# A change to a kernel

A Trainium2 kernel in Tile. Each change is traced through the code before it is run; then its result is given, and at the end why.

## The inputs

From the reference program:

~~~python
D_MODEL = 1024
BATCH = 1
SEQ = 1024
DEPTH = 2
SC_GROUPS = 8
SC_WIDTH = 512
SC_WIDTH_CONV = 3
CF_GROUPS = 8
CF_WIDTH = 512
CF_WIDTH_CONV = 31
EV_IN = 3 * SC_WIDTH + 2 * CF_WIDTH
EV_OUT_IN = SC_WIDTH + CF_WIDTH
LRU_HEADS = 8
LRU_WIDTH = 512
LRU_BLOCK = LRU_WIDTH // LRU_HEADS
LRU_CONV = 4
LRU_C = 8.0
DIL_PATTERNS = ((128, 1), (512, 4), (2048, 16))
N_DIL_GROUPS = len(DIL_PATTERNS)
DIL_HEADS = 4
DIL_HEAD_DIM = 64
DIL_OUT = DIL_HEADS * DIL_HEAD_DIM
DIL_QKV = N_DIL_GROUPS * DIL_OUT
ATTN_BLOCK = 128
OD_IN = 2 * LRU_WIDTH + 3 * DIL_QKV
OD_OUT_IN = LRU_WIDTH + DIL_OUT
D_FF = 2816
FFN_CONV = 3
N_EVEN = (DEPTH + 1) // 2
N_ODD = DEPTH // 2
EPS = 1e-6
kernel_name = "hybrid_conv_lru_dilated_trunk"
_drawn_inputs = setup_inputs
def setup_inputs(seed: int = 0) -> dict:
    key = jax.random.key(seed)
    ks = iter(jax.random.split(key, 40))
    f32 = jnp.float32
    def nrm(shape, fan_in):
        return jax.random.normal(next(ks), shape, f32) * (fan_in ** -0.5)
    def gain(shape):
        return 1.0 + 0.05 * jax.random.normal(next(ks), shape, f32)
    def bias(shape):
        return 0.01 * jax.random.normal(next(ks), shape, f32)
    u = jax.random.uniform(next(ks), (N_ODD, LRU_WIDTH), f32, minval=0.9, maxval=0.999)
    a0 = u ** (1.0 / LRU_C)
    lam = jnp.log(a0) - jnp.log1p(-a0)
    return {
        "x": jax.random.normal(next(ks), (BATCH, SEQ, D_MODEL), f32),
        "mix_norm_g": gain((DEPTH, D_MODEL)),
        "ffn_norm_g": gain((DEPTH, D_MODEL)),
        "ev_w_in": nrm((N_EVEN, D_MODEL, EV_IN), D_MODEL),
        "ev_sc_conv_w": nrm((N_EVEN, SC_WIDTH_CONV, SC_WIDTH), SC_WIDTH_CONV),
        "ev_cf_conv_w": nrm((N_EVEN, CF_WIDTH_CONV, CF_WIDTH), CF_WIDTH_CONV),
        "ev_cf_conv_b": bias((N_EVEN, CF_WIDTH)),
        "ev_cf_ln_g": gain((N_EVEN, CF_WIDTH)),
        "ev_cf_ln_b": bias((N_EVEN, CF_WIDTH)),
        "ev_w_out": nrm((N_EVEN, EV_OUT_IN, D_MODEL), EV_OUT_IN),
        "od_w_in": nrm((N_ODD, D_MODEL, OD_IN), D_MODEL),
        "od_lru_conv_w": nrm((N_ODD, LRU_CONV, LRU_WIDTH), LRU_CONV),
        "od_lru_conv_b": bias((N_ODD, LRU_WIDTH)),
        "od_lru_wa": nrm((N_ODD, LRU_HEADS, LRU_BLOCK, LRU_BLOCK), LRU_BLOCK),
        "od_lru_ba": bias((N_ODD, LRU_WIDTH)),
        "od_lru_wx": nrm((N_ODD, LRU_HEADS, LRU_BLOCK, LRU_BLOCK), LRU_BLOCK),
        "od_lru_bx": bias((N_ODD, LRU_WIDTH)),
        "od_lru_lam": lam,
        "od_q_norm_g": gain((N_ODD, DIL_HEAD_DIM)),
        "od_k_norm_g": gain((N_ODD, DIL_HEAD_DIM)),
        "od_w_out": nrm((N_ODD, OD_OUT_IN, D_MODEL), OD_OUT_IN),
        "ffn_w_gate": nrm((DEPTH, D_MODEL, D_FF), D_MODEL),
        "ffn_w_up": nrm((DEPTH, D_MODEL, D_FF), D_MODEL),
        "ffn_conv_w": nrm((DEPTH, FFN_CONV, D_FF), FFN_CONV),
        "ffn_conv_b": bias((DEPTH, D_FF)),
        "ffn_w_down": nrm((DEPTH, D_FF, D_MODEL), D_FF),
    }
def setup_inputs(seed=0):
    import zlib
    import numpy as np
    out = dict(_drawn_inputs(seed))
    spreads = {}
    factors = {'ev_cf_conv_b': 4.472,
     'ev_cf_ln_b': 8.0,
     'od_lru_conv_b': 2.811,
     'od_lru_ba': 64.0,
     'od_lru_bx': 55.104,
     'od_q_norm_g': 8.0,
     'od_k_norm_g': 8.0,
     'ffn_conv_b': 8.0}
    for name, (base, spread) in spreads.items():
        noise = np.random.default_rng([zlib.crc32(name.encode()), seed]).standard_normal(out[name].shape)
        drawn = base * np.exp(spread * noise) if base else spread * noise
        out[name] = __import__('jax').numpy.asarray(drawn.astype(out[name].dtype))
    for name, factor in factors.items():
        out[name] = (out[name] * factor).astype(out[name].dtype)
    return out
~~~

## The kernel

This version passes the check below. Parts that the changes do not touch are left out, as marked.

~~~python
import math
from contextlib import ExitStack
import numpy as np
import concourse.bass as bass
import concourse.tile as tile
from concourse import mybir
from concourse._compat import with_exitstack
F32 = mybir.dt.float32
F32R = mybir.dt.float32r
AF = mybir.ActivationFunctionType
ALU = mybir.AluOpType
AX = mybir.AxisListType
P = 128
# ... lines 14 to 16 left out
KD = D // P
EPS = 1e-6
NEG = -1.0e30
DFF = 2816
NF = DFF // P
# ... lines 22 to 35 left out
U_F = (28, 28 + 66 + 26 + 6)
U_LRU = 28 + 66
U_QKV = U_LRU + 8
U_ODOUT = U_QKV + 18
NU = U_F[1] + 66
@with_exitstack
def trunk(ctx, tc, x, wpk, par, wgate, masks, ident, out):
    nc = tc.nc
    cpool = ctx.enter_context(tc.tile_pool(name="cpool", bufs=1))
    hpool = ctx.enter_context(tc.tile_pool(name="hpool", bufs=8))
    xpool = ctx.enter_context(tc.tile_pool(name="xpool", bufs=4))
    npool = ctx.enter_context(tc.tile_pool(name="npool", bufs=1))
    wpool = ctx.enter_context(tc.tile_pool(name="wpool", bufs=4))
    rpool = ctx.enter_context(tc.tile_pool(name="rpool", bufs=2))
    dpool = ctx.enter_context(tc.tile_pool(name="dpool", bufs=1, space=bass.MemoryType.DRAM))
    uid = [0]
    def nm(s):
        uid[0] += 1
        return f"{s}_{uid[0]}"
    def h_tile():
        return hpool.tile([P, 4, 512], F32R, tag="hT", name=nm("hT"))
    def g_tile(dt=F32):
        return E["g"].tile([P, 1024], dt, tag="g", name=nm("g"))
    def x_tile(a=4, b=512):
        return xpool.tile([P, a, b], F32, tag="x", name=nm("x"))
    class X:
        def __init__(self):
            self.t = [x_tile() for _ in range(2)]
        def c(self, c, n=1):
            a = self.t[c // 4]
            return a[:, c % 4, :] if n == 1 else a[:, c % 4:c % 4 + n, :]
    E = {}
    def e_tile(dt=F32):
        return E["e"].tile([P, 1024], dt, tag="e", name=nm("e"))
    def mm_tile():
        return E["mm"].tile([P, 1024], F32, tag="mm", name=nm("mm"))
    def tr_tile(shape):
        return E["tr"](shape)
    def open_g(st):
        E["g"] = st.enter_context(tc.tile_pool(name=nm("gp"), bufs=8, reuse_waits="tile"))
    def open_e(st):
        E["e"] = st.enter_context(tc.tile_pool(name=nm("ep"), bufs=7, reuse_waits="tile"))
        E["t"] = lambda: e_tile()[:, 0:512]
    def t_tile():
        return E["t"]()
    def open_side(st):
        for key, bufs in (("hy", 2), ("tp", 6)):
            E[key] = st.enter_context(tc.tile_pool(name=nm(key + "p"), bufs=bufs, side="right", reuse_waits="tile"))
        E["t"] = lambda: E["tp"].tile([P, 512], F32, tag="tp", name=nm("tp"))
    def open_gate(st):
        for key, bufs in (("r2", 2), ("s", 6)):
            E[key] = st.enter_context(tc.tile_pool(name=nm(key + "p"), bufs=bufs, side="left", reuse_waits="tile"))
        open_tr(st, 2)
    def open_down(st):
        E["rd"] = st.enter_context(tc.tile_pool(name=nm("rdp"), bufs=8, side="left", reuse_waits="tile"))
        E["ud"] = st.enter_context(
            tc.tile_pool(name=nm("udp"), bufs=2, space=bass.MemoryType.PSUM, reuse_waits="tile"))
        E["tr"] = lambda shape: E["ud"].tile(shape, F32, tag="ud", name=nm("ud"))
    def hy_tile():
        return E["hy"].tile([P, 4, 512], F32R, tag="hy", name=nm("hy"))
    def hw_tile():
        return wpool.tile([P, 4, 512], F32R, tag="w", name=nm("w"))
    def u_tile():
        return E["u"].tile([P, 512], F32, tag="u", name=nm("u"))
    def open_psum(st, mm_bufs, tr_bufs):
        E["mm"] = st.enter_context(
            tc.tile_pool(name=nm("mmp"), bufs=mm_bufs, space=bass.MemoryType.PSUM, reuse_waits="tile"))
        open_tr(st, tr_bufs)
    def open_tr(st, tr_bufs):
        trp = st.enter_context(
            tc.tile_pool(name=nm("trp"), bufs=tr_bufs, space=bass.MemoryType.PSUM, reuse_waits="tile"))
        E["tr"] = lambda shape: trp.tile(shape, F32, tag="tr", name=nm("tr"))
# ... lines 108 to 119 left out
    def raw_tile():
        return rpool.tile([P, 1024], F32, tag="raw", name=nm("raw"))
    def fetch(u):
        raw = raw_tile()
# ... lines 124 to 128 left out
    last_lo = [None]
    def split(raw, alloc, parts=(slice(0, 1024),)):
        hi, lo = w_pair() if alloc is None else (alloc(), alloc())
        for p in parts:
            nc.scalar.copy(hi[:, p], raw[:, p])
            last_lo[0] = nc.vector.tensor_sub(lo[:, p], raw[:, p], hi[:, p].bitcast(F32))
        return hi, lo
    def load_w(u, alloc=None):
        raw = raws.pop(u) if u in raws else fetch(u)
        return split(raw, alloc, cuts) if u == U_EVIN else split(raw, alloc)
    xs = [X() for _ in range(2)]
    nc.scalar.dma_start(parm[:, 0:32], par[:, 0:32])
    raw0 = raws[U_EVIN] = raw_tile()
    cuts = slice(0, 256), slice(256, 1024)
    nc.scalar.dma_start(raw0[:, cuts[0]], wpk[U_EVIN, :, cuts[0]])
    for c in range(2):
        nc.sync.dma_start(xs[0].c(c), x[0, :, c, :])
    nc.sync.dma_start(raw0[:, cuts[1]], wpk[U_EVIN, :, cuts[1]])
    for i in range(1, 8):
        hf, c = i // 4, 2 * (i % 4)
        nc.sync.dma_start(xs[hf].c(c, 2), x[hf, :, c:c + 2, :])
# ... lines 150 to 157 left out
    def pc(name, i=0):
        c = _C[name] + i
        return parm[:, c:c + 1]
    xscr = [dpool.tile([2, P, KD, 512], F32, name=f"xscr{i}") for i in range(3)]
    fscr = [dpool.tile([NF // 2, 7, P, 512], F32, name=f"fscr{i}") for i in range(2)]
    vscr = dpool.tile([2, S, 256], F32, name="vscr")
    ascr = dpool.tile([2, S, 264], F32, name="ascr")
    class Pair:
        def __init__(self):
            self.t = [[h_tile() for _ in range(2)] for _ in range(2)]
        def hi(self, k):
            return self.t[0][k // 4][:, k % 4, :]
        def lo(self, k):
# ... lines 171 to 173 left out
    def colvec(sm, nt, scale):
# ... lines 175 to 177 left out
        rs = cpool.tile([P, nt], F32, tag=f"rs{nt}", bufs=4, name=nm("rs"))
        nc.vector.tensor_scalar(rs, pv, scale, EPS, ALU.mult, ALU.add)
        nc.gpsimd.tensor_tensor(rs, rs, nhalf[:, :nt], ALU.pow)
        return rs
    def diag(dg, rs, nt):
        for T in range(nt):
            nc.scalar.activation(dg[:, T * P:(T + 1) * P], idt, AF.Identity, scale=rs[:, T:T + 1])
    class Norm:
        def __init__(self, n, xs):
            self.n, self.xs, self.acc, self.rs, self.dg, self.br = n, xs, {}, {}, {}, None
        def gain(self, c):
            return pc("ng", 8 * self.n + c)
        def stat(self, hf, c):
            xk = self.xs[hf].c(c)
            if hf not in self.acc:
                self.acc[hf] = npool.tile([P, 512], F32, tag="acc", name=nm("acc"))
                nc.scalar.activation(self.acc[hf], xk, AF.Square)
            else:
                sq = t_tile()
                nc.scalar.activation(sq, xk, AF.Square)
                nc.vector.tensor_add(self.acc[hf], self.acc[hf], sq)
        def prep(self, hf):
            self.rs[hf] = rs = colvec(self.acc[hf], 4, 1.0 / D)
            self.dg[hf] = t_tile()
            diag(self.dg[hf], rs, 4)
        def spread(self, hf):
            ps = tr_tile([P, 512])
            mm(ps, one1, self.dg[hf][:, 0:512], True, True)
            if self.br is None:
                self.br = npool.tile([P, 1024], F32, tag="br", name=nm("br"))
            nc.scalar.copy(self.br[:, hf * 512:(hf + 1) * 512], ps)
        def part(self, hi, lo, src, scale=None):
            if scale is None:
                nc.scalar.copy(hi, src)
                nc.vector.tensor_sub(lo, src, hi.bitcast(F32))
            else:
                nc.scalar.activation(hi, src, AF.Identity, scale=scale)
                nc.vector.scalar_tensor_tensor(lo, src, scale, hi.bitcast(F32), ALU.mult, ALU.subtract)
    class Plain(Norm):
        def __init__(self, n, xs):
            super().__init__(n, xs)
            self.hT = [Pair(), None]
        def put(self, hf, c):
            if self.hT[hf] is None:
                self.hT[hf] = Pair()
            h = self.hT[hf]
            self.part(h.hi(c), h.lo(c), self.xs[hf].c(c), self.gain(c))
    class Fast(Norm):
        def __init__(self, n, xs):
            super().__init__(n, xs)
            self.op = {}
        def tiles(self, name):
            if name not in self.op:
                a = {"T1": hy_tile, "T2": hw_tile, "T3": hw_tile}.get(name, h_tile)
                self.op[name] = (a(), a())
            return self.op[name]
        def split(self, name, k, src, scale=None):
            hi, lo = self.tiles(name)
            self.part(hi[:, k, :], lo[:, k, :], src, scale)
        def put0(self, c):
            self.split("B11" if c < 4 else "B21", c % 4, self.xs[0].c(c), self.gain(c))
        def put1(self):
            x0, x1 = self.xs[0].c, self.xs[1].c
            for k in range(4):
                t1 = x0(k)
# ... lines 243 to 265 stand in the diff
        o = ps[:, hf * 512:(hf + 1) * 512]
        for k in range(KD):
            hook(k)
            c = slice(k * P, (k + 1) * P)
            mm(o, wh[:, c], h.hi(k), k == 0, False)
            mm(o, wl[:, c], h.hi(k), False, False)
            mm(o, wh[:, c], h.lo(k), False, k == KD - 1)
    def in_full(ps, w, hT):
        wh, wl = w
        for k in range(KD):
            c = slice(k * P, (k + 1) * P)
            for hf in range(2):
                o = ps[:, hf * 512:(hf + 1) * 512]
                mm(o, wh[:, c], hT[hf].hi(k), k == 0, False)
                mm(o, wh[:, c], hT[hf].lo(k), False, False)
            for hf in range(2):
                o = ps[:, hf * 512:(hf + 1) * 512]
                mm(o, wl[:, c], hT[hf].hi(k), False, k == KD - 1)
    def in_first(units, norm, hooks):
        pss, ws = [], []
        for hf in range(2):
            for i, u in enumerate(units):
                if hf == 0:
                    ws.append(load_w(u))
                    pss.append(mm_tile())
                in_part(pss[i], ws[i], norm.hT, hf, lambda k: hooks.get((hf, i, k), lambda: None)())
# ... lines 292 to 297 left out
    def out_pair(xs, hf, cp, parts):
# ... lines 299 to 301 left out
        for i, ((ah, al), (wh, wl)) in enumerate(parts):
            for cc in range(2):
                c = slice((2 * cp + cc) * P, (2 * cp + cc + 1) * P)
# ... lines 305 to 308 left out
        xv = xs[hf].c(2 * cp, 2)
        nc.vector.tensor_add(xv, xv, ps.rearrange("p (a b) -> p a b", a=2))
    def conv_rest(t, src, ws, n):
        for j in range(1, n):
            nc.vector.scalar_tensor_tensor(t[:, j:], src[:, :S - j], ws(n - 1 - j), t[:, j:], ALU.mult, ALU.add)
    def rows4():
        t = [h_tile().rearrange("p (a b) c -> p a (b c)", b=2) for _ in range(2)]
# ... lines 316 to 318 left out
    def spill(xs, n):
        def f(hf, c):
            nc.sync.dma_start(xscr[n][hf, :, c, :], xs[hf].c(c))
        return f
    def early_gate(layer, f, alloc=None):
        raw = fetch(U_F[layer] + 2 * f)
        return (raw,) + split(raw, alloc)
    class Weights:
        def __init__(self, u, early=None):
            self.made = {}
            if early is None:
                gate = fetch(u)
            else:
                gate, hi, lo = early
                for name, c in (("A11", slice(0, 512)), ("A12", slice(512, 1024))):
                    self.made[name] = (hi[:, c], lo[:, c])
            up = E["r2"].tile([P, 1024], F32, tag="r2", name=nm("r2"))
            nc.sync.dma_start(up, wpk[u + 1])
            self.s = {"A11": gate[:, 0:512], "A12": gate[:, 512:1024],
# ... lines 338 to 343 stand in the diff
                self.s[name] = t_tile()
                nc.vector.tensor_tensor(self.s[name], self.s[a], self.s[b], op)
            if name in self.made:
                return self.made.pop(name)
            w = E["s"].tile([P, 2, 512], F32R, tag="s", name=nm("s"))
            nc.scalar.copy(w[:, 0, :], self.s[name])
            nc.vector.tensor_sub(w[:, 1, :], self.s[name], w[:, 0, :].bitcast(F32))
            return w[:, 0, :], w[:, 1, :]
    def product(bank, w, b, first):
        (wh, wl), (bh, bl) = w, b
        for k in range(4):
            c = slice(k * P, (k + 1) * P)
            for j, (l, r) in enumerate(((wh[:, c], bh), (wh[:, c], bl), (wl[:, c], bh))):
                nc.tensor.matmul(bank, lhsT=l, rhs=r[:, k, :], start=first and k + j == 0,
                                 stop=k == 3 and j == 2, skip_group_check=True)
# ... lines 359 to 393 stand in the diff
        if f % 2 == 0:
            nc.vector.scalar_tensor_tensor(a[:, lo], X, -1.0, t[:, lo], ALU.mult, ALU.mult)
            nc.vector.tensor_add(d, a[:, lo], a[:, hi])
            nc.sync.dma_start(fs[0], a[:, hi])
            nc.sync.dma_start(fs[5], a[:, lo])
            for i in (2, 3, 4):
                nc.sync.dma_start(fs[i], d)
        else:
            nc.vector.tensor_mul(a[:, lo], t[:, lo], X)
            nc.vector.tensor_sub(d, a[:, lo], a[:, hi])
            nc.sync.dma_start(fs[1], a[:, hi])
            nc.sync.dma_start(fs[6], a[:, lo])
            nc.gpsimd.dma_start(fs[3], a[:, lo], accum_op=ALU.add)
            nc.gpsimd.dma_start(fs[5], a[:, lo], accum_op=ALU.add)
            nc.gpsimd.dma_start(fs[4], d, accum_op=ALU.add)
        yield
    def down(layer, xin, make, between):
        NK = NF // 2
        steps = [(l, k) for l in range(4) for k in range(NK)]
        kp, raw, ops = {}, {}, {}
# ... lines 414 to 425 left out
        def load(i):
            l, k = steps[i]
            u = U_F[layer] + 44 + 2 * k
            fs = fscr[layer][k]
            def rd():
                return E["rd"].tile([P, 2, 512], F32, tag="rd", name=nm("rd"))
            def rr():
                return rpool.tile([P, 2, 512], F32, tag="raw", name=nm("raw"))
# ... lines 434 to 441 left out
            elif l == 1:
# ... lines 443 to 445 left out
            elif l == 2:
# ... lines 447 to 454 left out
        def operands(i):
            l, k = steps[i]
            r, kt = list(raw.pop(i)), kp[k]
# ... lines 458 to 462 left out
            elif l == 2:
# ... lines 464 to 466 left out
            hi, lo = al(), al()
            for j, src in enumerate(r):
                c = slice(2 * j, 2 * j + 2)
                nc.scalar.copy(hi[:, c, :], src)
                nc.vector.tensor_sub(lo[:, c, :], src, hi[:, c, :].bitcast(F32))
            ops[i] = (hi, lo)
        LA, LO = 4, 2
        load(0)
        load(1)
        yield
        operands(0)
        for i in range(2, LA):
            load(i)
        yield
        xs, done = [X() for _ in range(2)], None
        for hf, h in ((1, 0), (0, 0), (0, 1), (1, 1)):
            for c in (4 * h, 4 * h + 2):
                nc.sync.dma_start(xs[hf].c(c, 2), xin[hf, :, c:c + 2, :])
        M = 4
        bx = [E["tr"]([P, 512]) if m < 2 else u_tile() for m in range(M)]
        bz = [u_tile() for _ in range(M)]
        def times(bank, o, w, b, first):
            hi, lo = o
            for m in range(M):
                c = slice(m * P, (m + 1) * P)
                for j, (l, r) in enumerate(((hi, hi), (hi, lo), (lo, hi))):
                    nc.tensor.matmul(bank[m], lhsT=l[:, w, c], rhs=r[:, b, :], start=first and j == 0,
                                     stop=j == 2, skip_group_check=True)
        def to_x(hf, c, bank, op=ALU.add):
            v = xs[hf].c(c)
            nc.vector.tensor_tensor(v, v, bank, op)
        operands(1)
        for i, (l, k) in enumerate(steps):
# ... lines 500 to 503 left out
            o = ops.pop(i)
            if l == 3:
                if k == 3:
                    between(done)
# ... lines 508 to 520 left out
            elif l == 1:
                for m in range(M):
                    to_x(0, m, bx[m])
                for m in range(M):
                    to_x(0, 4 + m, bz[m], ALU.subtract)
            elif l == 2:
                done = make(xs)
                for m in range(M):
                    to_x(0, m, bz[m], ALU.subtract)
                    done(0, m)
                for m in range(M):
                    to_x(0, 4 + m, bx[m])
                    done(0, 4 + m)
                for m in range(M):
                    to_x(1, 4 + m, bx[m])
            else:
                for m in range(M):
                    done(1, m)
                for m in range(M):
                    to_x(1, 4 + m, bz[m], ALU.subtract)
                    done(1, 4 + m)
        yield
    def ffn(layer, norm, xin, make, between, st, early):
        st2 = ExitStack()
        E["u"] = st.enter_context(
# ... lines 546 to 565 stand in the diff
                d = down(layer, xin, make, between)
                next(d)
            elif n == len(order) - 3:
                next(d)
        st2.close()
        st3 = ExitStack()
        open_down(st3)
        next(d)
        st3.close()
        st.close()
    def mixer0(xs, norm, hooks):
        hT = norm.hT
        us, taps, ptaps = [], [], []
        NPT = 9
        def cf_evac(j, pa, pg):
            sg, t = e_tile(), g_tile()
            nc.vector.tensor_mul(sg, norm.br, pg)
            nc.scalar.activation(sg, sg, AF.Sigmoid)
            nc.vector.tensor_mul(sg, sg, norm.br)
            nc.vector.tensor_mul(t, sg, pa)
            u = e_tile()
            nc.scalar.activation(u, t, AF.Identity, bias=pc("cfb", j), scale=pc("cfw", 4 * 30 + j))
            us.append(u)
            def dve(s):
                return lambda: nc.vector.scalar_tensor_tensor(
                    u[:, s:], t[:, :S - s], pc("cfw", 4 * (30 - s) + j), u[:, s:], ALU.mult, ALU.add)
            box = {}
            def pool(s):
                def f():
                    w = pc("cfw", 4 * (30 - s) + j)
                    if s == 1:
                        box["a"] = g_tile()
                        nc.vector.memset(box["a"][:, 0:1], 0.0)
                        nc.scalar.activation(box["a"][:, 1:], t[:, :S - 1], AF.Identity, scale=w)
                    else:
                        tmp = e_tile()
                        nc.scalar.activation(tmp[:, s:], t[:, :S - s], AF.Identity, scale=w)
                        nc.gpsimd.dma_start(box["a"][:, s:], tmp[:, s:], accum_op=ALU.add)
# ... lines 604 to 606 left out
            taps.append(lambda: nc.vector.tensor_add(u, u, box["a"]))
        def run(n, m):
            for _ in range(min(m, len(ptaps))):
                ptaps.pop(0)()
            for _ in range(min(n, len(taps))):
                taps.pop(0)()
# ... lines 613 to 626 left out
        for j in range(4):
# ... lines 628 to 630 left out
            nc.vector.tensor_mul(c, norm.br, pcv)
            nc.vector.tensor_mul(c, c, norm.br)
# ... lines 633 to 642 left out
            ysc.append(split(t, r_tile))
# ... lines 644 to 646 left out
        def out_sc(i):
            out_pair(xs, i // 4, i % 4, parts)
# ... lines 649 to 661 left out
        for j in range(4):
            nc.vector.scalar_tensor_tensor(us[j], pm, -1.0 / 512.0, us[j], ALU.mult, ALU.add)
# ... lines 664 to 672 left out
        rs = colvec(sq, 8, 1.0 / 512.0)
        dg = e_tile()
        diag(dg, rs, 8)
# ... lines 676 to 680 left out
        for j in range(4):
            nc.vector.tensor_mul(us[j], us[j], pr)
            nc.scalar.activation(us[j], us[j], AF.Silu, bias=pc("lnb", j), scale=pc("lng", j))
            nc.scalar.copy(vh[j], us[j])
            nc.vector.tensor_sub(vl[j], us[j], vh[j].bitcast(F32))
            ycf.append((vh[j], vl[j]))
# ... lines 687 to 689 left out
    def lru(norm):
        hT = norm.hT
# ... lines 692 to 696 left out
        nc.vector.scalar_tensor_tensor(ab, lam, -1.0, lam, ALU.mult, ALU.min)
# ... lines 698 to 702 left out
        nc.vector.tensor_scalar(sp, z2, 1.0 / 17.0, 1.0 / 15.0, ALU.mult, ALU.add)
        for n in (13, 11, 9, 7, 5, 3, 1):
            nc.vector.tensor_mul(sp, sp, z2)
            nc.vector.tensor_scalar(sp, sp, 1.0 / n, None, ALU.add)
        nc.vector.tensor_mul(sp, sp, z)
        nc.vector.tensor_scalar(ab, lam, -1.0, 0.0, ALU.mult, ALU.max)
        nc.vector.scalar_tensor_tensor(sp, sp, 2.0, ab, ALU.mult, ALU.add)
        nc.vector.tensor_scalar(sp, sp, 4.0, None, ALU.mult)
        graw = raw_tile()
        nc.sync.dma_start(graw, wgate)
        gh, gl = split(graw, lambda: e_tile(F32R))
        xca, ra = ([t[:, j, :] for t in (x_tile(2, 1024), x_tile(2, 1024)) for j in range(2)] for _ in range(2))
        def conv(j, px):
            xc = xca[j]
            xb = e_tile()
            nc.vector.tensor_mul(xb, norm.br, px)
            nc.scalar.activation(xc, xb, AF.Identity, bias=pc("lrb", j), scale=pc("lrw", 12 + j))
            conv_rest(xc, xb, lambda i: pc("lrw", 4 * i + j), 4)
            return xc, split(xc, lambda: e_tile(F32R))
        def gates(j, xc, xp):
            xh, xl = xp
            gts = []
            for gi, bn in ((0, "ba"), (1, "bx")):
                c = slice((4 * gi + j) * P, (4 * gi + j + 1) * P)
                gt = g_tile() if gi else ra[j]
                for hf in range(2):
# ... lines 729 to 733 left out
                    nc.scalar.activation(gt[:, s], ps, AF.Sigmoid, bias=pc(bn, j))
                gts.append(gt)
            r, ix = gts
            nc.gpsimd.tensor_mul(ix, ix, xc)
            nc.scalar.activation(r, r, AF.Tanh, scale=sp[:, j:j + 1])
# ... lines 739 to 744 left out
        def scan(r, ix, rc):
            nc.scalar.activation(r, r, AF.Sqrt)
            nc.vector.scalar_tensor_tensor(r, r, 2.0, rc, ALU.mult, ALU.mult)
            nc.gpsimd.tensor_mul(ix, ix, r)
            nc.vector.tensor_scalar(rc, rc, 2.0, -1.0, ALU.mult, ALU.add)
            nc.vector.tensor_tensor_scan(r, rc, ix, 0.0, ALU.mult, ALU.add)
            return r
        pxs = in_first([U_LRU + j for j in range(3)], norm,
                       {(1, 0, 4): lambda: norm.prep(1), (1, 1, 2): lambda: norm.spread(1)})
        cv = [conv(j, pxs[j]) for j in range(3)]
        cv.append(conv(3, in_unit(U_LRU + 3, hT)))
        conv_end = last_lo[0].ins
        ys, sts = [], []
        for j in range(4):
            sts.append(gates(j, *cv[j]))
            pg = in_unit(U_LRU + 4 + j, hT)
            y = g_tile()
            nc.vector.tensor_mul(y, norm.br, pg)
            nc.scalar.activation(y, y, AF.Gelu_apprx_tanh)
            ys.append(y)
# ... lines 765 to 771 left out
    def attention(ys, norm1, st):
        hT = norm1.hT
        sp_ = st.enter_context(tc.tile_pool(name="attsb", bufs=2, reuse_waits="tile"))
        pS = st.enter_context(tc.tile_pool(name="pS", bufs=2, space=bass.MemoryType.PSUM, reuse_waits="tile"))
        pT_ = st.enter_context(tc.tile_pool(name="pT", bufs=2, space=bass.MemoryType.PSUM, reuse_waits="tile"))
        pM = st.enter_context(tc.tile_pool(name="pM", bufs=2, space=bass.MemoryType.PSUM, reuse_waits="tile"))
        def small(shape, tag, bufs=4, dt=F32):
            return sp_.tile(shape, dt, tag=tag, bufs=bufs, name=nm(tag))
        def pt_tile(shape):
            return pT_.tile(shape, F32, tag="pt", name=nm("pt"))
        def project(g, which, consume):
            u = U_QKV + 6 * g + 2 * which
            ws = [load_w(u), load_w(u + 1)]
            later = defer.pop() if defer else None
            for tt in range(4):
                ps = pM.tile([P, 2, 256], F32, tag="pm", name=nm("pq"))
                for q in range(2):
# ... lines 789 to 791 left out
                    for k in range(KD):
                        wh, wl = ws[k // 4]
                        c = slice((k % 4) * 256, (k % 4 + 1) * 256)
                        hi, lo = h.hi(k)[:, o:o + P], h.lo(k)[:, o:o + P]
# ... lines 796 to 802 left out
                    yield
            if later:
                defer.append(later)
        defer = []
        def undefer():
            while defer:
                defer.pop(0)()
        def rstd(T):
            return norm1.rs[T // 4][:, T % 4:T % 4 + 1]
        def scaled(tt, dv, ps):
            for q in range(2):
                nc.scalar.activation(dv[:, q, :], ps[:, q, :], AF.Identity, scale=rstd(2 * tt + q))
        def qk_proj(g, which, dst):
            d = DIL[g][1]
            gcol = qgs if which == 0 else pc("kg")
            def consume(tt, ps):
# ... lines 819 to 821 left out
                for q in range(2):
                    nc.scalar.activation(qn[:, 4 * q:4 * q + 4, :], hv[:, 4 * q:4 * q + 4, :], AF.Square,
                                         scale=rstd(2 * tt + q))
                nc.vector.tensor_reduce(ss, qn, AX.X, ALU.add)
                nc.gpsimd.tensor_scalar(ss, ss, 1.0 / DH, EPS, ALU.mult, ALU.add)
                nc.gpsimd.tensor_tensor(ss, ss, nhalf, ALU.pow)
                for q in range(2):
                    nc.vector.tensor_scalar(ss[:, 4 * q:4 * q + 4], ss[:, 4 * q:4 * q + 4], rstd(2 * tt + q),
                                            None, ALU.mult)
                nc.vector.tensor_mul(qn, hv, ss.unsqueeze(2).broadcast_to([P, 8, DH]))
                def turn():
# ... lines 833 to 838 left out
                    for pr in range(2):
# ... lines 840 to 842 left out
                        nc.scalar.activation(dv, src, AF.Identity, scale=gcol)
                return turn
            yield from project(g, which, consume)
        def v_proj(g, dst):
# ... lines 847 to 856 left out
            yield from project(g, 2, consume)
# ... lines 858 to 860 left out
            for blk in range(8):
                dv = dst[blk // 4][:, (blk % 4) * 256:(blk % 4 + 1) * 256]
                if g == 1:
                    r, b = blk // 2, blk % 2
                    sv = src.rearrange("(b i r) c -> b r i c", i=P, r=d)[b, r]
                    nc.sync.dma_start(dv, sv)
                else:
                    for rr in range(2):
                        sv = src.rearrange("(i r) c -> r i c", r=d)[2 * blk + rr]
                        nc.sync.dma_start(dv[rr * 64:(rr + 1) * 64, :], sv)
        def qkv(g, box):
            box["v"] = [g_tile(), g_tile()]
            box["k"], box["q"] = ([t[:, 0, :], t[:, 1, :]] for t in (x_tile(2, 1024), x_tile(2, 1024)))
            yield from v_proj(g, box["v"])
            yield from qk_proj(g, 1, box["k"])
            yield from qk_proj(g, 0, box["q"])
        def blocks(g):
            d = DIL[g][1]
            L = S // d
            if g == 2:
                return [(m * P, 1) for m in range(8)]
            return [(r * L + b * P, 2 if b else 1) for r in range(d) for b in range(L // P)]
        def attend(g, box, bi, consume):
            base, nk = blocks(g)[bi]
            qs, ks, vs = box["q"], box["k"], box["v"]
            t = {}
            def scores():
                sc = t["sc"] = pS.tile([P, 2, 2, 256], F32, tag="S", name=nm("S"))
# ... lines 889 to 898 left out
                elif g == 2:
# ... lines 900 to 907 left out
                nc.vector.tensor_scalar(nmx, mx, -1.0, None, ALU.mult)
                for h in range(NH):
                    nc.scalar.activation(sm[:, h, :nk * P], sm[:, h, :nk * P], AF.Exp, bias=nmx[:, h:h + 1],
                                         accum_out=den[:, h:h + 1])
                return nmx
            def turn():
                sm = t["sm"]
                pT = t["pT"] = small([P, 2, 4, P], "pT", 2)
                for kk in range(nk):
# ... lines 917 to 919 left out
                    if kk == 0:
                        nc.scalar.copy(pT[:, kk], tp)
                    else:
                        nc.vector.tensor_copy(pT[:, kk], tp)
            def values():
# ... lines 925 to 932 left out
                nc.scalar.copy(res[:, 0:256], o)
# ... lines 934 to 936 left out
        nc.vector.tensor_scalar(qgs, pc("qg"), DH ** -0.5, None, ALU.mult)
# ... lines 938 to 949 left out
        def run(gen, n=1):
            for _ in range(n):
                if next(gen, 0) == 0:
                    return False
            return True
        def weave(att, gen):
            att[0][0]()
            for i in range(8):
                run(gen)
                if i < 7:
                    last = att[i + 1][0]()
                run(gen)
                att[i][1]()
                run(gen)
                att[i][2]()
            while run(gen):
                pass
            undefer()
            return last
        box = {2: {}, 1: {}, 0: {}}
        with tc.high_priority(offset=200):
            for _ in qkv(2, box[2]):
                pass
        undefer()
        weave([attend(2, box[2], bi, spill_att(2)) for bi in range(8)], qkv(1, box[1]))
        last = weave([attend(1, box[1], bi, spill_att(1)) for bi in range(8)], qkv(0, box[0]))
        xs = {}
        def reload(hf, after):
            xs[hf] = X()
            for i, t in enumerate(xs[hf].t):
                nc.vector.tensor_copy(t[:, 0:4:2, 0:1].rearrange("p a b -> p (a b)"), after[:, 2 * i:2 * i + 2])
            for c in range(0, KD, 2):
                nc.sync.dma_start(xs[hf].c(c, 2), xscr[1][hf, :, c:c + 2, :])
        yh, yl = rows4(), rows4()
        for j in range(4):
            nc.scalar.copy(yh[j], ys[j])
            nc.vector.tensor_sub(yl[j], ys[j], yh[j].bitcast(F32))
        reload(0, last)
# ... lines 988 to 992 left out
        at = {}
        def combine(bi, res):
# ... lines 995 to 1005 left out
            nc.vector.tensor_reduce(M, z.rearrange("p g h -> p h g"), AX.X, ALU.add)
# ... lines 1007 to 1013 left out
            if bi % 2 == 0:
                at[bi // 2] = E["g"].tile([P, 4, 256], F32R, tag="g", name=nm("at"))
            aq = at[bi // 2]
            o = slice((bi % 2) * P, (bi % 2 + 1) * P)
            def turn():
# ... lines 1019 to 1021 left out
                nc.scalar.copy(aq[:, 0:2, o], tp)
                nc.vector.tensor_sub(aq[:, 2:4, o], tp, aq[:, 0:2, o].bitcast(F32))
            return turn
        def out_lru(hf, c):
            ps = pM.tile([P, 512], F32, tag="pm", name=nm("pl"))
# ... lines 1027 to 1032 left out
            nc.vector.tensor_add(xs[hf].c(c), xs[hf].c(c), ps)
        def out_att(q, cp):
            ps = pM.tile([P, 2, 256], F32, tag="pm", name=nm("pa"))
            for cc in range(2):
                cs = slice((2 * cp + cc) * P, (2 * cp + cc + 1) * P)
                for i, (wh, wl) in enumerate(patt):
                    mm(ps[:, cc, :], wh[:, cs], at[q][:, i, :], i == 0, False)
                    mm(ps[:, cc, :], wh[:, cs], at[q][:, 2 + i, :], False, False)
                    mm(ps[:, cc, :], wl[:, cs], at[q][:, i, :], False, i == 1)
            xv = xs[q // 2].c(2 * cp, 2)[:, :, (q % 2) * 256:(q % 2 + 1) * 256]
            nc.vector.tensor_add(xv, xv, ps)
        norm = Fast(3, xs)
        keep = spill(xs, 2)
        E["tr"] = pt_tile
        E["t"] = lambda: small([P, 512], "k2", 3)
        att = [attend(0, box[0], bi, combine) for bi in range(8)]
# ... lines 1049 to 1053 left out
                9: [(out_lru, 1, c) for c in range(8)] + [(out_att, 2, c) for c in range(4)]}
        for n in range(10):
            if n < 8:
                nmx[n] = att[n][0]()
                fetch_R(n)
            if n == 3:
                patt = [load_w(U_ODOUT + 4 + k, r_tile) for k in range(2)]
# ... lines 1061 to 1066 stand in the diff
                att[n - 1][1]()
            for fn, *a in f[1:]:
                fn(*a)
            if n in (7, 8):
                for c in range(4 * (n - 7), 4 * (n - 7) + 4):
                    keep(0, c)
                    norm.stat(0, c)
                    norm.put0(c)
            if 1 <= n <= 8:
                tn[n - 1] = att[n - 1][2]()
            if 2 <= n <= 9:
                tn[n - 2]()
# ... lines 1079 to 1084 stand in the diff
    norm = Plain(0, xs)
    for hf in range(2):
        for c in range(KD):
            norm.put(hf, c)
    for c in range(KD):
        norm.stat(0, c)
    def second():
        norm.spread(0)
        for c in range(KD):
            norm.stat(1, c)
    parts = mixer0(xs, norm, {(0, 2, 4): lambda: norm.prep(0), (1, 0, 0): second,
                              (1, 1, 4): lambda: norm.prep(1), (1, 2, 2): lambda: norm.spread(1)})
# ... lines 1097 to 1099 left out
    norm2 = Fast(2, xs)
    keep = spill(xs, 0)
    for hf in range(2):
        for cp in range(4):
            out_pair(xs, hf, cp, parts)
            if (hf, cp) == (0, 1):
                early = [early_gate(0, f, r_tile) for f in range(2)]
            elif (hf, cp) == (1, 1):
                norm2.prep(0)
            elif (hf, cp) == (1, 2):
                norm2.spread(0)
            for c in (2 * cp, 2 * cp + 1):
                keep(hf, c)
                if hf == 0:
                    norm2.stat(0, c)
# ... lines 1115 to 1117 left out
    box = {}
    def to_mixer1(xs):
        n, keep = Plain(1, xs), spill(xs, 1)
        box["n"] = n
        def f(hf, c):
            keep(hf, c)
            n.stat(hf, c)
            n.put(hf, c)
        return f
    def between0(done):
        box["n"].prep(0)
        box["n"].spread(0)
    ffn(0, norm2, xscr[0], to_mixer1, between0, st, early)
    norm = box["n"]
# ... lines 1132 to 1138 left out
    norm, early = attention(ys, norm, st)
    st.close()
    stw.close()
    def to_out(xs):
        return lambda hf, c: nc.sync.dma_start(out[hf, :, c, :], xs[hf].c(c))
    st = ExitStack()
    open_side(st)
    ffn(1, norm, xscr[2], to_out, lambda done: None, st, early)
# ... lines 1147 to 1201 left out
def kernel(**inputs):
# ... lines 1203 to 1207 left out
    for name, a in packed.items():
        a = np.ascontiguousarray(a)
        arrays[f"in_{name}_dram"] = a
        args.append(nc.dram_tensor(f"in_{name}_dram", a.shape, F32, kind="ExternalInput").ap())
    args.append(nc.dram_tensor("out_0_dram", (2, P, KD, 512), F32, kind="ExternalOutput").ap())
# ... lines 1213 to 1216 left out
~~~

## The check

Each version is built for the chip and then run in the instruction-level simulator with its race detector on. The run must end, and the outputs must be finite and agree with the reference within bounds. A version can fail by a data race, a semaphore race, a deadlock, NaN or inf, wrong values, a read of memory that it has not written, or a refusal by the build. The simulator fills memory that was never written with NaN and refuses most reads of bytes that still belong to an earlier tile. Tile gives a tile its slot at its first write; tiles of one tag take their slots in the order in which the code first writes them, while other ready work may be reordered; a deadlock over slots is found when the kernel is built. The race detector takes semaphore waits and drains, with what follows from them, as order. Queue order serves between TensorE's matmuls and transposes, except in the row-tile case below; on another engine it does not order a compute instruction's write after an earlier compute instruction's read, whatever the distance. It also counts as data races, when nothing orders them, two engines on one PSUM bank and 32-partition quadrant, reads included; two matmuls from different row tiles of one tiling mode into one bank and quadrant; and two Pool instructions in which different Q7 cores both read or both write the same 16 partitions, the cores being counted from each operand's start partition. A wait on an engine's compute instruction covers its earlier compute instructions. Most reads of SBUF or PSUM bytes last written under another tensor's name are refused, padding included.

## Change 1, to the kernel above

~~~diff
--- before.py
+++ after.py
@@ -243,23 +243,28 @@
                 nc.vector.tensor_sub(t1, x1(k), t1)
                 nc.scalar.activation(t1, t1, AF.Identity, scale=self.gain(k))
                 self.split("T1", k, t1)
+            yield
             b22 = [t_tile() for _ in range(4)]
             for k in range(4):
-                nc.scalar.activation(b22[k], x1(4 + k), AF.Identity, scale=self.gain(4 + k))
-                nc.vector.tensor_sub(x0(k), b22[k], x0(k))
-                self.split("T2", k, x0(k))
-            for k in range(4):
+                t2 = x1(4 + k)
+                nc.scalar.activation(b22[k], t2, AF.Identity, scale=self.gain(4 + k))
                 self.stat(1, 4 + k)
+                nc.vector.tensor_sub(t2, b22[k], x0(k))
+                self.split("T2", k, t2)
+            yield
             for k in range(4):
                 self.split("B22", k, b22[k])
+            yield
+            for k in range(4):
                 self.stat(1, k)
                 nc.vector.scalar_tensor_tensor(x1(k), x1(k), self.gain(k), b22[k], ALU.mult, ALU.subtract)
-            for k in range(4):
                 self.split("T3", k, x1(k))
+            yield
             for k in range(4):
                 t4 = x0(4 + k)
-                nc.vector.scalar_tensor_tensor(t4, t4, self.gain(4 + k), x0(k), ALU.mult, ALU.subtract)
+                nc.vector.scalar_tensor_tensor(t4, t4, self.gain(4 + k), x1(4 + k), ALU.mult, ALU.subtract)
                 self.split("T4", k, t4)
+            yield
     def in_part(ps, w, hT, hf, hook):
         wh, wl = w
         h = hT[hf]
@@ -338,6 +343,8 @@
                       "A21": up[:, 0:512], "A22": up[:, 512:1024]}
         SUMS = {"S1": ("A21", "A22", ALU.add), "S2": ("S1", "A11", ALU.subtract),
                 "S4": ("A12", "S2", ALU.subtract), "S3": ("A21", "A11", ALU.subtract)}
+        def ready(self, name):
+            self.made[name] = self.get(name)
         def get(self, name):
             if name not in self.s:
                 a, b, op = self.SUMS[name]
@@ -359,35 +366,52 @@
     def gate_up(layer, f, norm, w):
         w, op = w or Weights(U_F[layer] + 2 * f), norm.op
         X, Y, Z = u_tile(), u_tile(), u_tile()
-        wa = x_tile()
-        g, s5, s1 = wa[:, 0:2, :].rearrange("p a b -> p (a b)"), wa[:, 2, :], wa[:, 3, :]
-        a, s6 = g, s1
         lo, hi = slice(0, 512), slice(512, 1024)
+        v, late = {}, []
+        def evac(fn):
+            late.append(fn) if f == 1 else fn()
+        def flush():
+            while late:
+                late.pop(0)()
+        def first():
+            wa = x_tile()
+            v["g"], v["s5"], v["s1"] = wa[:, 0:2, :].rearrange("p a b -> p (a b)"), wa[:, 2, :], wa[:, 3, :]
+            nc.scalar.copy(v["s1"], X)
+        def gate():
+            wb = x_tile()
+            v["t"], v["d"] = wb[:, 0:2, :].rearrange("p a b -> p (a b)"), wb[:, 2, :]
+            g, t = v["g"], v["t"]
+            nc.vector.tensor_mul(g, g, norm.br)
+            nc.scalar.activation(t, g, AF.Identity, bias=pc(f"fb{layer}", f), scale=pc(f"fw{layer}", 44 + f))
+            conv_rest(t, g, lambda i: pc(f"fw{layer}", 22 * i + f), 3)
+            nc.scalar.activation(t, t, AF.Silu)
+            nc.vector.tensor_mul(t, t, norm.br)
         product(X, w.get("A11"), op["B11"], True)
-        nc.scalar.copy(s1, X)
+        evac(first)
         yield
         product(Y, w.get("A12"), op["B21"], True)
-        nc.vector.tensor_add(g[:, lo], s1, Y)
+        evac(lambda: nc.vector.tensor_add(v["g"][:, lo], v["s1"], Y))
         yield
         product(Z, w.get("S1"), op["T1"], True)
-        nc.scalar.copy(s5, Z)
+        evac(lambda: nc.scalar.copy(v["s5"], Z))
         yield
+        flush()
+        s6 = v["s1"]
         product(X, w.get("S2"), op["T2"], False)
         nc.scalar.copy(s6, X)
         yield
         product(Z, w.get("S4"), op["B22"], False)
-        nc.vector.tensor_add(g[:, hi], s6, Z)
-        nc.vector.tensor_mul(g, g, norm.br)
-        wb = x_tile()
-        t, d = wb[:, 0:2, :].rearrange("p a b -> p (a b)"), wb[:, 2, :]
-        nc.scalar.activation(t, g, AF.Identity, bias=pc(f"fb{layer}", f), scale=pc(f"fw{layer}", 44 + f))
-        conv_rest(t, g, lambda i: pc(f"fw{layer}", 22 * i + f), 3)
-        nc.scalar.activation(t, t, AF.Silu)
-        nc.vector.tensor_mul(t, t, norm.br)
+        nc.vector.tensor_add(v["g"][:, hi], s6, Z)
+        if f >= 2:
+            gate()
         yield
+        s5 = v["s5"]
         product(X, w.get("S3"), op["T3"], False)
         nc.vector.tensor_add(s5, s5, X)
         yield
+        if f < 2:
+            gate()
+        a, t, d = v["g"], v["t"], v["d"]
         product(X, w.get("A22"), op["T4"], False)
         fs = fscr[layer][f // 2]
         nc.vector.tensor_mul(a[:, hi], t[:, hi], s5)
@@ -546,20 +570,22 @@
             tc.tile_pool(name=nm("up"), bufs=6, space=bass.MemoryType.PSUM, reuse_waits="tile"))
         open_gate(st2)
         w = [Weights(U_F[layer] + 2 * f, early[f]) for f in range(2)]
-        norm.put1()
+        more = norm.put1()
+        next(more)
+        for f in range(2):
+            w[f].ready("S1")
+        next(more)
         gen = {f: gate_up(layer, f, norm, w[f] if f < 2 else None) for f in range(NF)}
         order = [0, 0, 1, 1, 0, 1, 0, 0, 0, 1, 0, 1, 1]
         for f in range(2, NF):
             order += [f, f - 1] + [f] * 5
         order.append(NF - 1)
         for n, f in enumerate(order):
-            if n == 2 and 0 not in norm.rs:
-                norm.prep(0)
-            elif n == 3 and norm.br is None:
-                norm.spread(0)
-            elif n == 5:
+            if n in (5, 7, 9):
+                next(more)
+            elif n == 8:
                 norm.prep(1)
-            elif n == 7:
+            elif n == 10:
                 norm.spread(1)
             next(gen[f])
             if n == len(order) - 6:
@@ -1061,6 +1087,8 @@
             if n == 8:
                 reload(1, nmx[7])
             f = fill[n]
+            if n == 9:
+                norm.prep(0)
             for fn, *a in f[:1]:
                 fn(*a)
             if 1 <= n <= 8:
@@ -1079,6 +1107,8 @@
         early = [early_gate(1, f) for f in range(2)]
         for cp in range(4):
             out_att(3, cp)
+            if cp == 0:
+                norm.spread(0)
             for c in (2 * cp, 2 * cp + 1):
                 keep(1, c)
         return norm, early
~~~

### Trace

1. Hunks in order.
 - `put1` becomes a generator with five yields. It now writes T2 into `x1(4 + k)` instead of `x0(k)`, interleaves `self.stat(1, 4 + k)` with the `b22` writes, and makes T4 read `x1(4 + k)`. Buffers: the four x tiles, tag "tp" (from `t_tile`), and the operand tiles.
 - `Weights` gains `ready`, which stores a made operand early (tags "tp" and "s").
 - `gate_up` delays `wa = x_tile()` and, for f == 1, its evacuations. The gate work moves later for f < 2 (tag "x", PSUM tag "u").
 - `ffn` pumps `more` and calls `ready("S1")` for f = 0 and 1. `prep(1)` and `spread(1)` move to n = 8 and 10.
 - `attention` calls `norm.prep(0)` at n == 9 and `norm.spread(0)` at cp == 0.

2. Does the algebra of `put1` survive? Phase 1 leaves `x0(k)` = g·(x1−x0), which is T1. In phase 2 `t2 = x1(4 + k)`. `b22[k]` is its gained copy, `self.stat(1, 4 + k)` squares the unchanged x1(4+k), and only then does `nc.vector.tensor_sub(t2, b22[k], x0(k))` overwrite it with B22 − T1. T3 is still gain·x1(k) − b22. T4 is gain·x0(4+k) − x1(4+k), and x1(4+k) now holds T2, so the value is the old one. The statistics are read before either overwrite. Values agree.

3. Does the number of yields match the pumps? There are yields after T1, T2, B22, T3 and T4, which makes five. The calls are two before the loop and three at n = 5, 7 and 9. No StopIteration arises.

4. Does each product find its operand? f = 0 runs at n = 0, 1, 4, 6, 7, 8, 10 with B11, B21, T1, T2, B22, T3, T4. B22 is made at n = 5 and used at 7. T3 is made at 7, just before use at 8. T4 is made at 9 and used at 10. f = 1 runs at n = 2, 3, 5, 9, 11, 12 and then in the later order, always after f = 0. Operands are named in time.

5. Does `wa` obtain an x slot? `xpool` has 4 slots, and the two X objects hold all four. The last reader of x0's first tile is now the T2 subtraction of phase 2, so `wa` of f = 0 can take that slot at n = 0. For f = 1, `first` sits in `late` until `flush()` in its fourth advance, n = 9. The preceding `next(more)` has by then written T4, the last user of the other three tiles. In code order that is sound, provided phase 2 itself can run.

6. PSUM: six "u" tiles for f = 0 and 1 (X, Y, Z each) plus two "tr" tiles make eight banks, as before. The f = 1 evacuations are delayed until `flush()`, which stands before `product(X, w.get("S2"), ...)`, so X is read before S2 accumulates onto it. No new tile is needed there.

7. Now tag "tp". `open_side` gives `("tp", 6)` and sets `E["t"]` to it. In layer 1, `open_side(st)` is called right before `ffn(1, ...)`. Layer 0's call is not in the printed lines, but T1 needs `E["hy"]`, which only `open_side` sets.
 - How many "tp" tiles live at once? After the first `next(more)`, the loop `w[f].ready("S1")` runs for f = 0 and 1. Each `get("S1")` executes `self.s[name] = t_tile()` and writes A21 + A22 into it. "S1" is also an input of S2: `"S2": ("S1", "A11", ALU.subtract)`. So raw S1 stays live until `get("S2")`, which for f = 0 comes at n = 6 and for f = 1 at n = 9. Live: 2.
 - The second `next(more)` takes `b22`, four tiles. Each is read last by the T3 `scalar_tensor_tensor` in phase 4, so none is freed inside phase 2.

8. Phase 2 by hand.
 - k = 0: `b22[0]` written, live 3. `self.stat(1, 4)`: if hf 1 has no accumulator yet, it writes `acc` from `npool` directly, with no "tp" tile.
 - k = 1: `b22[1]`, live 4. `stat(1, 5)` does `sq = t_tile()`, live 5. sq is freed after the add into `acc`, back to 4.
 - k = 2: `b22[2]`, live 5. sq makes 6, and is then freed.
 - k = 3: `b22[3]`, live 6 (S1 of f = 0, S1 of f = 1, b22[0..3]). `stat(1, 7)` then writes another `sq`, a seventh tile in six slots.

9. Could a later instruction free a slot first?
 - S1 of f = 0 is freed by the S2 subtraction, which writes a new "tp" tile itself. That tile is later in tag order than the blocked sq, and no slot is free for it anyway while it still reads S1. The same holds for f = 1.
 - `b22[0]` is freed only after its T3 instruction, which overwrites `x1(0)`. That write must follow the Square of `stat(1, 0)` reading `x1(0)`, and that Square writes its own new "tp" sq, later in tag order than the blocked one. The same holds for b22[1..3] with `stat(1, 1)` to `stat(1, 3)`.
 So every one of the six holders is released only through a later "tp" tile. The wait is a cycle, and reordering ready work does not open it.

10. Did the old order have this? There `put1` ran whole before any `get("S1")`, so its peak was four b22 plus one sq, five of six. The early `ready("S1")` adds two and makes seven. The difference is introduced by this change.

11. Remaining places, briefly. `prep(0)` at n = 9 in `attention` follows the last `stat(0, c)` at n = 8, and its dg tile comes from the "k2" tag of three, read by `spread(0)` at cp == 0. The lines around it are partly left out and are not guessed at. In layer 0, `prep(0)` and `spread(0)` are already called in the out_pair loop. Dropping them from `ffn` therefore leaves `norm.br` written. No fault is met earlier there.

12. Weighing: the values, the yield count, the x slots and the PSUM tiles close. The "tp" tag asks for seven live tiles from six slots, on every schedule and at the latest in layer 1. Since slots are settled when the kernel is built, the forecast is a slot deadlock at build time, before any race or value could be seen.

Verdict before the run: it deadlocks (chance of passing: 4 in 100).

### Result

The version deadlocked.

~~~text
DeadlockException: Deadlock detected!
Tile raw_295_2593 (needed by I-2594, InstDMACopy from kernel.py::124) is waiting for a slot of tag 'raw' of pool 'rpool' (bufs=2); all of that tag's slots are held by raw_212_1992, raw_215_1998.
Tile x_262_2318 (needed by I-2319, InstTensorCopy from kernel.py::379) is waiting for a slot of tag 'x' of pool 'xpool' (bufs=4); all of that tag's slots are held by x_5_93, x_6_94, x_7_95, x_8_96.
Tile r2_296_2595 (needed by I-2596, InstDMACopy from kernel.py::341) is waiting for a slot of tag 'r2' of pool 'r2p_238' (bufs=2); all of that tag's slots are held by r2_241_2238, r2_242_2240.
Tile tp_258_2297 (needed by I-2298, InstActivation from kernel.py::197) is waiting for a slot of tag 'tp' of pool 'tpp_205' (bufs=6); all of that tag's slots are held by tp_245_2260, tp_247_2265, tp_249_2270, tp_250_2271, tp_251_2272, tp_252_2273.
Tile hT_647_5361 (needed by I-5362, InstDMACopy from kernel.py::464) is waiting for a slot of tag 'hT' of pool 'hpool' (bufs=8); all of that tag's slots are held by hT_208_1956, hT_209_1957, hT_222_2046, hT_223_2047, hT_266_2373, hT_267_2374, hT_283_2489, hT_284_2490.
If the tiles on a line above must be live at the same time, raise bufs= for their tag or give some of them another tag.
  line 1243, in kernel: with tile.TileContext(nc, schedule_with_timeline_sim=True) as tc:
~~~

## Trying a fix

Steps 7 to 9 found it: tp_258_2297, waited for at line 197, is the `sq` of `stat(1, 7)`; tp_245 and tp_247 are the two raw S1, tp_249 to tp_252 are `b22`. A repair must take every `sq` out of the life of `b22`, phase 4 included.

~~~diff
--- before.py
+++ after.py
@@ -245,9 +245,10 @@
                 self.split("T1", k, t1)
             yield
+            for c in (4, 5, 6, 7, 0, 1, 2, 3):
+                self.stat(1, c)
             b22 = [t_tile() for _ in range(4)]
             for k in range(4):
                 t2 = x1(4 + k)
                 nc.scalar.activation(b22[k], t2, AF.Identity, scale=self.gain(4 + k))
-                self.stat(1, 4 + k)
                 nc.vector.tensor_sub(t2, b22[k], x0(k))
                 self.split("T2", k, t2)
@@ -257,5 +258,4 @@
             yield
             for k in range(4):
-                self.stat(1, k)
                 nc.vector.scalar_tensor_tensor(x1(k), x1(k), self.gain(k), b22[k], ALU.mult, ALU.subtract)
                 self.split("T3", k, x1(k))
@@ -582,5 +582,5 @@
         order.append(NF - 1)
         for n, f in enumerate(order):
-            if n in (5, 7, 9):
+            if n in (5, 6, 9):
                 next(more)
             elif n == 8:
~~~

All eight squares now come before `b22`, in the same summing order and before `x1` is overwritten, so "tp" peaks at six: two S1 and four `b22`. T3 needs no "tp" tile, and pumping it at n = 6 frees `b22` before f = 0 takes its S2 tile. After that the count stays below six. Tags "w", "hT" and "x" keep their order. The left-out lines and a race that the deadlock hid are the remaining risk. Chance of passing: 83 in 100.

The patched version passed the check.

The pass confirms that the squares before `b22`, with the T3 pump at n = 6, clear the slot deadlock; no chip ran it. The pump was not tested alone. The patch cures the fault and gives up the squares' interleaving with `b22` and T3; phase 2 still fills all six slots. "A repair must take every `sq` out of the life of `b22`" is too strong: a seventh slot, if space allowed, would also serve phase 2.

## Why change 1 failed

Tiles of one tag are first written in code order, a rule of Tile, so a blocked tile holds back every later tile of its tag. Other ready work may still be reordered, but it helps only when it frees a holder without a later tile of that tag.

The trace in hindsight. Steps 7 to 9 decided it, and they hold. One clause in step 5 is false without changing its conclusion: T4 is not the last user of x1's first tile, which T3 uses last, one phase earlier. Step 5's condition, "provided phase 2 itself can run", is what fails. Step 7 lacked layer 0's `open_side` call; the message, holding the first x tiles, places the stop in layer 0. Step 11 left gaps in the printed lines unguessed. The failing build says nothing of values, races or the order in `attention`, since no program came out. The patched version passed the check with the change's new T2, the late evacuations and the moved `prep` and `spread` calls still in it, and no second fault showed.

To carry over. When a change makes a temporary earlier, so that it stays live across a block drawing on the same tag, recount that tag's peak inside the block, one-trip scratch included. Then check whether any holder can end without a later tile of that tag.
